# A change to a kernel

A Trainium2 kernel in raw Bass. Each change is traced through the code before it is run; then its result is given, and at the end why.

## The inputs

From the reference program:

~~~python
D_MODEL = 2048
BATCH = 1
SEQ = 256
DEPTH = 1
N_META = 16
SSM_WIDTH = D_MODEL // 2
SSM_GROUP = 16
SSM_GROUPS = SSM_WIDTH // SSM_GROUP
SSM_STATE = 64
DT_MIN = 1e-3
DT_MAX = 1e-1
HEAD_DIM = 128
N_HEADS = (D_MODEL // 2) // HEAD_DIM
N_KV_HEADS = 2
ATTN_WIDTH = N_HEADS * HEAD_DIM
KV_WIDTH = N_KV_HEADS * HEAD_DIM
WINDOW = 128
BLOCK = 128
N_BRANCH = 2
IN_COLS = SSM_WIDTH + ATTN_WIDTH + 2 * KV_WIDTH + N_BRANCH * D_MODEL
PEER_HEADS = 8
PEER_KEYS = 128
PEER_N_EXPERTS = PEER_KEYS * PEER_KEYS
PEER_QDIM = 256
PEER_TOPK = 16
PEER_TOKEN_BLOCK = 256
NORM_EPS = 1e-6
NEG_INF = -1e30
kernel_name = "hybrid_s5_swa_peer_encoder"
_drawn_inputs = setup_inputs
def setup_inputs(seed: int = 0) -> dict:
    key = jax.random.key(seed)
    ks = jax.random.split(key, 28)
    f32 = jnp.float32
    def nrm(k, shape, scale):
        return jax.random.normal(k, shape, f32) * scale
    G, P, C = SSM_GROUPS, SSM_STATE, SSM_GROUP
    n = jnp.arange(P, dtype=f32)
    return {
        "x": nrm(ks[0], (BATCH, SEQ, D_MODEL), 1.0),
        "meta_tokens": nrm(ks[1], (N_META, D_MODEL), 1.0),
        "norm_mix": 1.0 + nrm(ks[2], (DEPTH, D_MODEL), 0.05),
        "w_in": nrm(ks[3], (DEPTH, D_MODEL, IN_COLS), D_MODEL ** -0.5),
        "b_gate": nrm(ks[4], (DEPTH, N_BRANCH * D_MODEL), 0.02),
        "ssm_lam_re": -0.5 + nrm(ks[5], (DEPTH, 2, G, P), 0.01),
        "ssm_lam_im": math.pi * n + nrm(ks[6], (DEPTH, 2, G, P), 0.01),
        "ssm_log_dt": jax.random.uniform(ks[7], (DEPTH, 2, G), f32, math.log(DT_MIN), math.log(DT_MAX)),
        "ssm_b_re": nrm(ks[8], (DEPTH, 2, G, P, C), (2.0 * C) ** -0.5),
        "ssm_b_im": nrm(ks[9], (DEPTH, 2, G, P, C), (2.0 * C) ** -0.5),
        "ssm_c_re": nrm(ks[10], (DEPTH, 2, G, C, P), 0.5),
        "ssm_c_im": nrm(ks[11], (DEPTH, 2, G, C, P), 0.5),
        "ssm_d": nrm(ks[12], (DEPTH, SSM_WIDTH), 1.0),
        "ssm_w_glu": nrm(ks[13], (DEPTH, SSM_WIDTH, SSM_WIDTH), SSM_WIDTH ** -0.5),
        "ssm_b_glu": nrm(ks[14], (DEPTH, SSM_WIDTH), 0.02),
        "attn_sink": nrm(ks[15], (DEPTH, N_HEADS), 1.0),
        "w_proj_ssm": nrm(ks[16], (DEPTH, SSM_WIDTH, D_MODEL), SSM_WIDTH ** -0.5),
        "w_proj_attn": nrm(ks[17], (DEPTH, ATTN_WIDTH, D_MODEL), ATTN_WIDTH ** -0.5),
        "w_out": nrm(ks[18], (DEPTH, D_MODEL, D_MODEL), D_MODEL ** -0.5),
        "norm_ffn": 1.0 + nrm(ks[19], (DEPTH, D_MODEL), 0.05),
        "peer_w_q": nrm(ks[20], (DEPTH, D_MODEL, PEER_HEADS * PEER_QDIM), D_MODEL ** -0.5),
        "peer_k1": nrm(ks[21], (DEPTH, PEER_HEADS, PEER_KEYS, PEER_QDIM // 2), (PEER_QDIM // 2) ** -0.5),
        "peer_k2": nrm(ks[22], (DEPTH, PEER_HEADS, PEER_KEYS, PEER_QDIM // 2), (PEER_QDIM // 2) ** -0.5),
        "peer_u": nrm(ks[23], (DEPTH, PEER_N_EXPERTS, D_MODEL), D_MODEL ** -0.5),
        "peer_v": nrm(ks[24], (DEPTH, PEER_N_EXPERTS, D_MODEL), 0.5),
        "norm_final": 1.0 + nrm(ks[25], (D_MODEL,), 0.05),
    }
def setup_inputs(seed=0):
    import zlib
    import numpy as np
    out = dict(_drawn_inputs(seed))
    spreads = {}
    factors = {'b_gate': 5.237, 'ssm_lam_re': 6.799, 'ssm_b_glu': 5.101, 'attn_sink': 5.299}
    for name, (base, spread) in spreads.items():
        noise = np.random.default_rng([zlib.crc32(name.encode()), seed]).standard_normal(out[name].shape)
        drawn = base * np.exp(spread * noise) if base else spread * noise
        out[name] = __import__('jax').numpy.asarray(drawn.astype(out[name].dtype))
    for name, factor in factors.items():
        out[name] = (out[name] * factor).astype(out[name].dtype)
    return out
~~~

## The kernel

This version passes the check below. Parts that the changes do not touch are left out, as marked.

~~~python
from contextlib import ExitStack
import concourse.bass as bass
from concourse import mybir
import numpy as np
F32 = mybir.dt.float32
F32R = mybir.dt.float32r
U32 = mybir.dt.uint32
ALU = mybir.AluOpType
ACT = mybir.ActivationFunctionType
AX_X = mybir.AxisListType.X
P = 128
D = 2048
KT = D // P
META, SEQ = 16, 256
L = META + SEQ
TT = SEQ // P
SSM_W, GROUPS, GC, ST = 1024, 64, 16, 64
CT = SSM_W // P
NST = 2 * GROUPS * ST // P
SPC = NST // CT
HEADS, KVH, HD = 8, 2, 128
# ... lines 22 to 27 left out
MAGIC = 1.5 * 2.0 ** 23
TWO_PI = 6.283185
HALF_PI = float(np.pi / 2)
UV = 4
W_UK, W_V, W_Q, W_GATE, W_GLU, W_PROJ, W_OUT, W_PQ, W_END = 0, 10, 12, 20, 52, 56, 72, 88, 104
# ... lines 33 to 39 left out
NSC = 6
def build(nc, W, keys, par, bw, cw, meta, x, gffn, gfin, u_tab, v_tab, out):
    top = ExitStack()
    with top:
        def sem(name):
            return top.enter_context(nc.semaphore(name))
        def sbt(stack, name, shape, dt=F32):
            return stack.enter_context(nc.sbuf_tensor(name, shape, dt))
        def over(*tensors):
            with ExitStack() as its:
                got = [sbt(its, name, shape, F32R) for name, shape in tensors]
# ... lines 51 to 73 left out
        uP, = over(("uP", [P, 2, 2, L]))
# ... lines 75 to 77 left out
        scal = sbt(mix, "scal", [P, CT, NSC, SPC])
        scur = sbt(mix, "scur", [P, 2, NSC, SPC])
        ucur = sbt(mix, "ucur", [P, 2, L])
        bwL, = over(("bwL", [P, 2, 2, 2, P]))
        bwt = sbt(mix, "bwt", [P, 2, 2, 2, P])
        cwt = sbt(mix, "cwt", [P, 2, SPC, 2, 32])
# ... lines 84 to 86 left out
        pre.close()
        scan = ExitStack()
# ... lines 89 to 100 stand in the diff
        fresh = sbt(post, "fresh", [P, 4, SEQ])
        mL = sbt(post, "mL", [P, KT, SEQ], F32R)
        wh2 = sbt(post, "wh2", [P, 2, D], F32R)
        post.close()
# ... lines 105 to 112 stand in the diff
        hTv = hT[:, :].rearrange("p (k t) -> p k t", k=KT)
        gt = gates[:, :].rearrange("p (b k t) -> p b k t", b=2, k=KT)
        exp_ = ExitStack()
        uv = sbt(exp_, "uv", [P, UV, 2, D])
# ... lines 117 to 119 left out
        gb = sbt(exp_, "gb", [P, 2, D])
# ... lines 121 to 136 left out
        ps = top.enter_context(nc.psum_tensor("ps", [P, 8, 512], F32))
# ... lines 138 to 141 left out
        iota = col("iota")
        alibi = col("alibi").rearrange("p (b t) -> p b t", b=TT)
        def wtile(n, m, c):
            return ring[:, n % RING, :].rearrange("p (m c) -> p m c", m=m, c=c)
# ... lines 146 to 175 left out
        s_cw = [sem("s_cw0"), sem("s_cw1")]
        s_scur, s_cpl = sem("s_scur"), sem("s_cpl")
# ... lines 178 to 191 stand in the diff
        s_gel, s_sgg, s_glu, s_sig, s_ya = sem("s_gel"), sem("s_sgg"), sem("s_glu"), sem("s_sig"), sem("s_ya")
        s_ybh, s_ybl = sem("s_ybh"), sem("s_ybl")
# ... lines 194 to 208 left out
        s_dg = sem("s_dg")
        s_ex = sem("s_ex")
# ... lines 211 to 224 stand in the diff
        def _(sp):
            def load_weights(n0, i):
                for s in range(RING):
                    sp.wait_ge(s_wdone, n0 + s + 1 + RING * i)
                    sp.dma_start(ring[:, (n0 + s) % RING, :],
                                 W[bass.ds(n0 + s + RING * i, 1), :, :].rearrange("a p n -> (a p) n")
                                 ).then_inc(s_w[(n0 + s) % RING], 16)
            sp.dma_start(xs[0:META, TT, :], meta).then_inc(s_x[TT], 16)
            for t in range(TT):
                sp.dma_start(xn[:, t, :], x[t * P:(t + 1) * P, :]).then_inc(s_x[t], 16)
            sp.dma_start(prm[:, :], par).then_inc(s_par, 16)
            with sp.Fori(0, W_GATE // RING) as i:
# ... lines 237 to 243 stand in the diff
                    sp.dma_start(cwt[:, cc, :, :, :].rearrange("p i r c -> p (i r c)"),
                                 cw[bass.ds(2 * b + cc, 1), :, :].rearrange("a p n -> (a p) n")).then_inc(s_cw[cc], 16)
                    load_weights(W_GATE + 4 * cc, 2 * b)
            with sp.Fori(0, (W_PQ - W_GLU) // RING + 1) as i:
                load_weights(W_GLU, i)
            sp.wait_ge(s_hs, 4 + TT * 4)
            sp.dma_start(keyt[:, :, :, :].rearrange("p h s n -> p (h s n)"), keys).then_inc(s_key, 16)
            sp.dma_start(gb[:, 0, :], gffn).then_inc(s_gbd, 16)
            sp.dma_start(gb[:, 1, :], gfin).then_inc(s_gfd, 16)
            with sp.Fori(0, (W_END - W_PQ) // RING - 1) as i:
                load_weights(W_PQ + RING, i)
            for t in range(TT):
                for c in range(2):
                    sp.wait_ge(s_fin, 2 * t + c + 1)
                    cols = slice(c * D // 2, (c + 1) * D // 2)
                    sp.dma_start(out[t * P:(t + 1) * P, cols], xn[:, t, cols]).then_inc(s_out, 16)
# ... lines 260 to 267 stand in the diff
            pool.wait_ge(s_hL, 4 + KT)
            pool.tensor_tensor(hTv, hH[:, :, :], hL[:, :, :], ALU.add).then_inc(s_hf, 1)
            with pool.Fori(0, HEADS // RING) as i:
                for q in range(RING):
# ... lines 272 to 325 stand in the diff
                    pool.tensor_tensor(fresh[:, q, :], gated[:, q % 2, 0, :], gated[:, q % 2, 1, :], ALU.add).then_inc(s_msum, 1)
                    pool.wait_ge(s_mh, 1 + q + 4 * i)
                    pool.tensor_tensor(flat(mL[:, bass.ds(q + 4 * i, 1), :]), fresh[:, q, :],
                                       flat(mH[:, bass.ds(q + 4 * i, 1), :]), ALU.subtract).then_inc(s_mT, 1)
            for T in range(TT):
                with pool.Fori(0, PH // 2) as g:
                    for hh in range(2):
                        hd = T * PH + 2 * g + hh
                        pool.wait_ge(s_eid, hd + 1)
                        for j in range(TOPK):
                            m = hd * TOPK + j
                            s = j % UV
                            at = bass.IndirectOffsetOnAxis(ap=eid[:, hh, j:j + 1], axis=0)
                            pool.wait_ge(s_dot, m + 1)
                            pool.sem_inc(s_lone, 1)
                            pool.indirect_dma_start(uv[:, s, 0, :], None, u_tab, at).then_inc(s_u[s], 16)
                            pool.wait_ge(s_ex, m + 1)
                            pool.sem_inc(s_lone, 1)
                            pool.indirect_dma_start(uv[:, s, 1, :], None, v_tab, at).then_inc(s_vv[s], 16)
        @block.scalar
        def _(act):
            act.sem_inc(s_hT, 4)
            act.sem_inc(s_uk, 2)
            act.sem_inc(s_qT[0], 1)
            act.sem_inc(s_qT[1], 1)
            act.sem_inc(s_gs, 2)
            act.sem_inc(s_h2T, 4)
            act.sem_inc(s_qp, 2)
            act.sem_inc(s_psc, 2)
            def high(n, i=0, back=2):
# ... lines 356 to 358 left out
                nc.scalar.activation(high_slot(n), ring[:, n % RING, :], ACT.Copy).then_inc(s_high, 1)
# ... lines 360 to 375 left out
            for k in range(KT):
                act.wait_ge(s_tr, k + 1)
                nc.scalar.activation(hH[:, k, :], ps[:, k % 4, 0:L], ACT.Copy, scale=col("gmix", k, k + 1)).then_inc(s_hT, 1)
            high(1)
            for m in range(W_V):
                act.wait_ge(s_wdone, RING + m + 1)
                high(m + 2)
                nc.scalar.activation(ukT[:, m, :], ps[:, m % 2, 0:L], ACT.Copy).then_inc(s_uk, 1)
                if m == SINES:
                    act.wait_ge(s_f0, 1)
                    nc.scalar.activation(disc[:, 6, :], disc[:, 4, :], ACT.Sin, scale=TWO_PI).then_inc(s_trig0, 1)
                    nc.scalar.activation(disc[:, 7, :], disc[:, 4, :], ACT.Sin, scale=TWO_PI / 2).then_inc(s_trig0, 1)
            high(W_Q)
            for t in range(TT):
                act.wait_ge(s_vp, t + 1)
                nc.scalar.activation(vr[:, t, :], ps[:, 2 + t, 0:KVH * HD], ACT.Copy).then_inc(s_ve, 1)
            act.wait_ge(s_wdone, RING + W_Q)
            nc.scalar.activation(vm[:, :], ps[0:META, 4, 0:KVH * HD], ACT.Copy).then_inc(s_ve, 1)
            high(W_Q + 1)
            def queries(h):
# ... lines 396 to 400 left out
                if h + 2 < HEADS:
                    high(W_Q + h + 2)
            queries(0)
            for h in range(HEADS):
                for qb in range(TT):
# ... lines 406 to 409 left out
                    nc.scalar.activation(pr[:, qb, :], lg[:, qb, :], ACT.Exp, bias=sm[:, qb, 0:1],
                                         accum_out=sm[:, qb, 1:2]).then_inc(s_pe, 1)
# ... lines 412 to 438 stand in the diff
                act.wait_ge(s_bw[cc], 16 * b + 16)
# ... lines 440 to 462 stand in the diff
            for m in range(CT):
                if m % 2 == 0:
# ... lines 465 to 471 left out
                nc.scalar.activation(gates[:, m * part:(m + 1) * part], gates[:, m * part:(m + 1) * part], ACT.Sigmoid
# ... lines 473 to 475 left out
            with act.Fori(0, KT // 4) as i:
                for q in range(4):
# ... lines 478 to 480 left out
                    nc.scalar.activation(flat(mH[:, bass.ds(q + 4 * i, 1), :]), fresh[:, q, :], ACT.Copy).then_inc(s_mh, 1)
# ... lines 482 to 525 left out
            nc.scalar.activation(sct[:, PH, :], ps[:, 6, 2 * NK:4 * NK], ACT.Copy, scale=st[:, 13:14]).then_inc(s_psc, 1)
# ... lines 527 to 543 left out
            for T in range(TT):
# ... lines 545 to 555 left out
                                         accum_out=st[:, 4 + n:5 + n]).then_inc(s_fsq, 1)
                act.wait_ge(s_frt, 3 * T + 3)
# ... lines 558 to 568 stand in the diff
            dve.sem_inc(s_hs, 4)
            dve.sem_inc(s_dot, UV)
# ... lines 571 to 577 left out
            def low(n, i=0):
                dve.wait_ge(s_high, nth_high(n) + 1 + RING * i)
                nc.vector.tensor_tensor(low_ring[:, n % RING, :], ring[:, n % RING, :],
                                        high_slot(n), ALU.subtract).then_inc(s_low, 1)
# ... lines 582 to 662 left out
            def softmax_front(h, qb):
                a = 2 * h + qb
                dve.wait_ge(s_sc, a + 1)
                nc.vector.scalar_tensor_tensor(lg[:, qb, 0:L], alibi[:, qb, :], float(2.0 ** (-8.0 * (h + 1) / HEADS)),
                                               ps[:, 6 + qb, 0:L], ALU.mult, ALU.add).then_inc(s_lg, 1)
# ... lines 668 to 676 left out
            def weights_T(h, qb):
                a = 2 * h + qb
                dve.wait_ge(s_pt, a + 1)
                nc.vector.tensor_copy(pT[0:META, qb, 0:P], ps[0:META, 2 + qb, 0:P]).then_inc(s_pT, 1)
# ... lines 681 to 693 left out
                values(h, 1)
# ... lines 695 to 700 stand in the diff
                dve.wait_ge(s_scur, 2 * ct + 2)
            def inputs_low(b, cc):
                dve.wait_ge(s_inH, 2 * (2 * b + cc) + 2)
                nc.vector.tensor_tensor(uP[:, cc, 1, :], ucur[:, cc, :], uP[:, cc, 0, :], ALU.subtract).then_inc(s_inL, 1)
# ... lines 705 to 781 stand in the diff
            nc.vector.tensor_tensor(ybL[:, :, :], ybT[:, :, :], ybH[:, :, :], ALU.subtract).then_inc(s_ybl, 1)
            dve.wait_ge(s_gel, 1)
            for m in range(CT):
# ... lines 785 to 789 left out
                nc.vector.tensor_tensor(yaL[:, m, :], fresh[:, m % 4, :], yaH[:, m, :], ALU.subtract).then_inc(s_ya, 1)
                if m in (5, 6):
                    low(W_PROJ + m - 5)
# ... lines 793 to 802 left out
            for n in range(W_OUT, W_PQ):
                c, g = (n - W_OUT) // 4, (n - W_OUT) % 4
                if g == 3:
                    dve.wait_ge(s_wdone, RING + n + 1)
                    for T in range(TT):
                        nc.vector.tensor_tensor(hs2[:, T, 512 * c:512 * (c + 1)], ps[:, 2 * ((c + 1) % 2) + T, :],
                                                xn[:, T, 512 * c:512 * (c + 1)], ALU.add).then_inc(s_hs, 1)
# ... lines 810 to 828 left out
            def select(hd, hh):
# ... lines 830 to 841 left out
                def rows(ap):
# ... lines 843 to 863 left out
            def experts(T, g, last=False):
                for hh in range(2):
# ... lines 866 to 872 left out
                    for j in range(TOPK):
                        m = hd * TOPK + j
                        dve.wait_ge(s_u[j % UV], 16 * (hd * (TOPK // UV) + j // UV + 1))
                        nc.vector.tensor_tensor_reduce(uv[:, j % UV, 0, :], uv[:, j % UV, 0, :], xn[:, T, :], 1.0, 0.0,
                                                       ALU.mult, ALU.add, av[:, hh, j:j + 1]).then_inc(s_dot, 1)
# ... lines 878 to 891 left out
            for T in range(TT):
# ... lines 893 to 897 left out
                nc.vector.tensor_reduce(st[:, 10:11], st[:, 4:8], AX_X, ALU.add).then_inc(s_frt, 1)
                dve.wait_ge(s_frt, 3 * T + 2)
                nc.vector.tensor_scalar(st[:, 11:12], st[:, 10:11], 1.0 / D, EPS, ALU.mult, ALU.add).then_inc(s_frt, 1)
# ... lines 901 to 904 left out
                for c in range(2):
                    cols = slice(c * D // 2, (c + 1) * D // 2)
                    nc.vector.scalar_tensor_tensor(xn[:, T, cols], ps[:, 4 * T + 2 * c:4 * T + 2 * c + 2, :].rearrange("p b n -> p (b n)"),
                                                   st[:, 13:14], gb[:, 1, cols], ALU.mult, ALU.mult).then_inc(s_fin, 1)
# ... lines 909 to 916 stand in the diff
            def product(dst, n0, rhs, kts=KT, block0=0):
                w = wtile(n0, KT, P)
                for k in range(kts):
                    ins = nc.tensor.matmul(dst, w[:, block0 + k, :], rhs(k), start=(k == 0), stop=(k == kts - 1))
                return ins
            def split_product(dst, n0, xh, xl, ks=range(KT), block0=0, last=KT - 1):
                wh, wl = whigh(n0, KT, P), wlow(n0, KT, P)
                for k in ks:
                    nc.tensor.matmul(dst, wh[:, block0 + k, :], xh(k), start=(k == 0), stop=False)
                    nc.tensor.matmul(dst, wh[:, block0 + k, :], xl(k), start=False, stop=False)
                    ins = nc.tensor.matmul(dst, wl[:, block0 + k, :], xh(k), start=False, stop=(k == last))
# ... lines 928 to 947 left out
            for k in range(KT):
# ... lines 949 to 952 left out
                for t in range(TT + 1):
                    c = slice(META + t * P, META + (t + 1) * P) if t < TT else slice(0, P)
                    dst = ps[:, 2 + t, 0:KVH * HD]
# ... lines 956 to 980 left out
            def transposes(h, qb):
# ... lines 982 to 989 left out
                for t in range(TT):
                    ins = nc.tensor.transpose(b0[:, (t + 1) * P:(t + 2) * P], pr[:, qb, META + t * P:META + (t + 1) * P], ident)
                ins.then_inc(s_pt, 1)
            def values(h, qb):
                a = 2 * h + qb
                kv = slice(h // 4 * HD, (h // 4 + 1) * HD)
# ... lines 996 to 998 left out
                o = ps[:, 4 + qb, 0:P]
# ... lines 1000 to 1015 stand in the diff
            queries(0, 1)
            for h in range(HEADS):
# ... lines 1018 to 1021 left out
                    queries(h + 1, 0)
# ... lines 1023 to 1087 stand in the diff
                if m >= 2:
                    pe.wait_ge(s_sig, m - 1)
# ... lines 1090 to 1093 left out
            pe.wait_ge(s_gs, 2 + GATES)
            with pe.Fori(0, KT // 4) as i:
# ... lines 1096 to 1109 left out
            for c in range(4):
                pe.wait_ge(s_hs, 2 * c + 2)
                for g in range(4):
# ... lines 1113 to 1117 left out
                    for k in range(4 * g, 4 * g + 4):
                        for T in range(TT):
                            dst, rows = ps[:, 2 * ((c + 1) % 2) + T, :], slice(T * P, (T + 1) * P)
# ... lines 1121 to 1139 left out
            def peer_scores(q, pair):
                hh, half = q // 2, q % 2
# ... lines 1142 to 1200 left out
def lay_out(a):
# ... lines 1202 to 1206 left out
    def rows(w, c):
# ... lines 1208 to 1231 left out
        np.broadcast_to(np.arange(L, dtype=np.float32), (P, L)), np.eye(P, dtype=np.float32), alibi,
        np.broadcast_to(np.arange(TOPK, dtype=np.float32), (P, TOPK)), column(f("norm_ffn")[0], KT)], axis=1)
# ... lines 1234 to 1258 left out
~~~

## The check

Each version is built for the chip and then run in the instruction-level simulator with its race detector on. The run must end, and the outputs must be finite and agree with the reference within bounds. A version can fail by a data race, a semaphore race, a deadlock, NaN or inf, wrong values, a read of memory that it has not written, or a refusal by the build. The simulator fills memory that was never written with NaN and refuses most reads of bytes that still belong to an earlier tile.

## Change 1, to the kernel above

~~~diff
--- before.py
+++ after.py
@@ -89,12 +89,12 @@
         bwH = sbt(scan, "bwH", [P, 2, 2, 2, P], F32R)
         cp = sbt(scan, "cp", [P, 2, 2, SPC, 32])
         cs = sbt(scan, "cs", [P, 4, SPC, 32])
-        tb = sbt(scan, "tb", [P, 3, L])
+        tb = sbt(scan, "tb", [P, 2, 2, L])
+        rnd = sbt(scan, "rnd", [P, 2, L])
         ang = sbt(scan, "ang", [P, 2, 2, L])
-        trig = sbt(scan, "trig", [P, 4, 2, L])
+        trig = sbt(scan, "trig", [P, 2, 2, 2, L])
         pa = sbt(scan, "pa", [P, 2, 2, L])
         pb = sbt(scan, "pb", [P, 2, 2, L])
-        gin = sbt(scan, "gin", [P, 2, 2, L])
         scan.close()
         post = ExitStack()
         gated = sbt(post, "gated", [P, 2, 2, SEQ])
@@ -105,8 +105,8 @@
         mix.close()
         h2f = hs2[:, :, :].rearrange("p t d -> p (t d)")
         def in_hs2(at):
-            return h2f[:, at * 4 * L:(at + 1) * 4 * L].rearrange("p (s r t) -> p s r t", s=2, r=2)
-        gst, oc, os_ = in_hs2(0), in_hs2(1), in_hs2(2)
+            return h2f[:, at * D:(at + 1) * D].rearrange("p (s u r t) -> p s u r t", s=2, u=2, r=2)
+        oc, os_ = in_hs2(0), in_hs2(1)
         lg = yT[:, :, :].rearrange("p k t -> p (k t)")[:, 0:2 * (L + 1)].rearrange("p (s t) -> p s t", s=2)
         disc = gates[:, 3 * D:3 * D + 24 * NST].rearrange("p (k n) -> p k n", k=24)
         xs = gates[:, 0:3 * D].rearrange("p (t d) -> p t d", t=3)
@@ -178,14 +178,13 @@
         s_inH, s_inL = sem("s_inH"), sem("s_inL")
         s_cp = sem("s_cp")
         s_bu = sem("s_bu")
-        s_vl = sem("s_vl")
-        s_tb, s_abs, s_trg = sem("s_tb"), sem("s_abs"), sem("s_trg")
+        s_tb, s_abs, s_trg, s_rnd = sem("s_tb"), sem("s_abs"), sem("s_trg"), sem("s_rnd")
         s_ang = sem("s_ang")
         s_ab = sem("s_ab")
         s_gin = sem("s_gin")
         s_gst = sem("s_gst")
         s_oc, s_os = sem("s_oc"), sem("s_os")
-        s_re, s_im = sem("s_re"), sem("s_im")
+        s_re = sem("s_re")
         s_y = sem("s_y")
         s_ye = sem("s_ye")
         s_gs = sem("s_gs")
@@ -211,14 +210,20 @@
         s_lone, s_lonev = sem("s_lone"), sem("s_lonev")
         s_acc = sem("s_acc")
         s_fsq, s_frt, s_fin, s_out = (sem(n) for n in ("s_fsq", "s_frt", "s_fin", "s_out"))
-        LAG = 4
-        RPL = 2 * SPC
+        LAG = 2
+        PPL = SPC
+        PPC = SPC // 2
         gates_v = gates[:, :].rearrange("p (g t) -> p g t", g=GATES)
         SINES = 6
         block = top.enter_context(nc.Block())
         BODIES = CT // 2
         def behind(b, t, k):
-            return (b, t - k) if t >= k else (b - 1, t - k + RPL)
+            return (b, t - k) if t >= k else (b - 1, t - k + PPL)
+        def place(t):
+            return t // PPC, t % 2, t % PPC // 2
+        def units(t):
+            cc, way, jp = place(t)
+            return slice(4 * jp + way, 4 * jp + way + 3, 2)
         def flat(ap):
             return ap.rearrange("p a n -> p (a n)")
         @block.sync
@@ -237,7 +242,7 @@
                 load_weights(0, i)
             with sp.Fori(0, CT // 2) as b:
                 for cc in range(2):
-                    sp.wait_ge(s_bu, SPC * (2 * b + cc) + 8)
+                    sp.wait_ge(s_bu, PPC * (2 * b + cc) + PPC)
                     sp.dma_start(bwt[:, cc, :, :, :].rearrange("p d r s -> p (d r s)"),
                                  bw[bass.ds(2 * b + cc, 1), :, :].rearrange("a p n -> (a p) n")).then_inc(s_bw[cc], 16)
                     sp.wait_ge(s_cp, 2 * (2 * b + cc) + 2)
@@ -260,8 +265,6 @@
             sp.wait_ge(s_out, 2 * 16 * TT)
         @block.gpsimd
         def _(pool):
-            pool.sem_inc(s_cp, 4)
-            pool.sem_inc(s_os, 4)
             pool.sem_inc(s_msum, 2)
             pool.wait_ge(s_high, 1)
             pool.tensor_tensor(low_ring[:, 0, :], ring[:, 0, :], high_slot(0), ALU.subtract).then_inc(s_first, 1)
@@ -272,54 +275,6 @@
                     pool.wait_ge(s_high, nth_high(W_Q + q) + 1 + RING * i)
                     pool.tensor_tensor(low_ring[:, (W_Q + q) % RING, :], ring[:, (W_Q + q) % RING, :],
                                        wh1[:, q % 2, :], ALU.subtract).then_inc(s_lowq, 1)
-            def out_matrices(b, cc, part):
-                ct = 2 * b + cc
-                cre, cim = cwt[:, cc, :, 0, :], cwt[:, cc, :, 1, :]
-                def co(k):
-                    return scur[:, cc, k, :].rearrange("p (i o) -> p i o", o=1).broadcast_to([P, SPC, 32])
-                if part == 0:
-                    pool.wait_ge(s_scur, 2 * ct + 2)
-                    pool.wait_ge(s_cw[cc], 16 * b + 16)
-                    pool.wait_ge(s_cp, 2 * ct + 4)
-                    pool.tensor_tensor(cs[:, 0], cre, co(2), ALU.mult).then_inc(s_cpl, 1)
-                    pool.tensor_tensor(cs[:, 1], cim, co(3), ALU.mult).then_inc(s_cpl, 1)
-                elif part == 1:
-                    pool.tensor_tensor(cs[:, 2], cre, co(4), ALU.mult).then_inc(s_cpl, 1)
-                    pool.tensor_tensor(cs[:, 3], cim, co(2), ALU.mult).then_inc(s_cpl, 1)
-                else:
-                    pool.wait_ge(s_cpl, 4 * ct + 4)
-                    pool.wait_ge(s_y, SPC * ct + 8)
-                    pool.tensor_tensor(cp[:, cc, 0], cs[:, 0], cs[:, 1], ALU.subtract).then_inc(s_cp, 1)
-                    pool.tensor_tensor(cp[:, cc, 1], cs[:, 2], cs[:, 3], ALU.subtract).then_inc(s_cp, 1)
-            def turn_inputs(b, t):
-                s, n = t % 2, RPL * b + t
-                pool.wait_ge(s_ab, 2 * n + 6)
-                pool.wait_ge(s_gst, 2 * n + 2)
-                pool.tensor_tensor(gin[:, s, 0], pa[:, s, 0], pb[:, s, 0], ALU.add).then_inc(s_gin, 1)
-                pool.tensor_tensor(gin[:, s, 1], pa[:, s, 1], pb[:, s, 1], ALU.subtract).then_inc(s_gin, 1)
-            def turn_back(b, t):
-                s, n, kept = t % 2, RPL * b + t, slice(0, SEQ) if t % 2 else slice(META, L)
-                pool.wait_ge(s_gst, 2 * n + 6)
-                pool.wait_ge(s_re, n + 1)
-                pool.tensor_tensor(os_[:, s, :, 0:SEQ], trig[:, t % 4, 1:2, kept].broadcast_to([P, 2, SEQ]),
-                                   gst[:, s, :, kept], ALU.mult).then_inc(s_os, 1)
-                pool.wait_ge(s_os, n + 5)
-                pool.wait_ge(s_oc, n + 5)
-                pool.tensor_tensor(oc[:, s, 1, 0:SEQ], oc[:, s, 1, 0:SEQ], os_[:, s, 0, 0:SEQ], ALU.add).then_inc(s_im, 1)
-            def scan_body(b, first=False):
-                for t in range(RPL):
-                    if t >= 1 or not first:
-                        turn_inputs(*behind(b, t, 1))
-                    if t >= 2 or not first:
-                        turn_back(*behind(b, t, 2))
-                    if t % SPC < 3:
-                        out_matrices(b, t // SPC, t % SPC)
-            scan_body(0, first=True)
-            with pool.Fori(1, BODIES) as b:
-                scan_body(b)
-            turn_inputs(*behind(BODIES, 0, 1))
-            turn_back(*behind(BODIES, 0, 2))
-            turn_back(*behind(BODIES, 1, 2))
             with pool.Fori(0, KT // 4) as i:
                 for q in range(4):
                     pool.wait_ge(s_pm, 3 + q + 4 * i)
@@ -412,27 +367,29 @@
                     if qb == 1 and h + 1 < HEADS:
                         queries(h + 1)
             def turns(b, t):
-                n, cc = RPL * b + t, t // SPC
-                if t % SPC == 0:
+                n = PPL * b + t
+                cc = t // PPC
+                if t % PPC == 0:
                     act.wait_ge(s_scur, 2 * (2 * b + cc) + 2)
                 act.wait_ge(s_ang, n + 1)
-                nc.scalar.activation(tb[:, t % 2, :], iota, ACT.Copy, scale=scur[:, cc, 0, t % SPC:t % SPC + 1]
+                at = units(t).start
+                nc.scalar.activation(tb[:, t % 2, 0, :], iota, ACT.Copy, scale=scur[:, cc, 0, at:at + 1])
+                nc.scalar.activation(tb[:, t % 2, 1, :], iota, ACT.Copy, scale=scur[:, cc, 0, at + 2:at + 3]
                                      ).then_inc(s_tb, 1)
             def cos_sin(b, t):
-                n = RPL * b + t
+                s, n = t % 2, PPL * b + t
                 act.wait_ge(s_ang, n + 3)
                 act.wait_ge(s_oc, n + 1)
                 act.wait_ge(s_os, n + 1)
-                nc.scalar.activation(ang[:, t % 2, 1, :], ang[:, t % 2, 0, :], ACT.Abs).then_inc(s_abs, 1)
-                nc.scalar.activation(trig[:, t % 4, 1, :], ang[:, t % 2, 0, :], ACT.Sin, scale=-TWO_PI).then_inc(s_trg, 1)
+                nc.scalar.activation(trig[:, s, 0, :, :], ang[:, s, :, :], ACT.Abs).then_inc(s_abs, 1)
+                nc.scalar.activation(trig[:, s, 1, :, :], ang[:, s, :, :], ACT.Sin, scale=-TWO_PI).then_inc(s_trg, 1)
                 act.wait_ge(s_abs, n + 1)
-                nc.scalar.activation(trig[:, t % 4, 0, :], ang[:, t % 2, 1, :], ACT.Sin, scale=-TWO_PI,
+                nc.scalar.activation(trig[:, s, 0, :, :], trig[:, s, 0, :, :], ACT.Sin, scale=-TWO_PI,
                                      bias=halfpi[:, :]).then_inc(s_trg, 1)
             def gate(b, t):
-                q = t // 2
-                g = SPC * b + q
+                g = SPC * b + t
                 act.wait_ge(s_wdone, RING + W_GATE + 1 + g)
-                nc.scalar.activation(flat(gates_v[:, bass.ds(g, 1), :]), ps[:, q % 2, 0:SEQ], ACT.Identity,
+                nc.scalar.activation(flat(gates_v[:, bass.ds(g, 1), :]), ps[:, t % 2, 0:SEQ], ACT.Identity,
                                      bias=prm[:, bass.ds(COLS["bgate"][0] + g, 1)]).then_inc(s_gs, 1)
             def inputs_high(b, cc):
                 nc.scalar.activation(uP[:, cc, 0, :], ucur[:, cc, :], ACT.Copy).then_inc(s_inH, 1)
@@ -440,23 +397,23 @@
                 nc.scalar.activation(bwH[:, cc, :, :, :].rearrange("p d r s -> p (d r s)"),
                                      bwt[:, cc, :, :, :].rearrange("p d r s -> p (d r s)"), ACT.Copy).then_inc(s_inH, 1)
             def scan_body(b, first=False):
-                for t in range(RPL):
+                for t in range(PPL):
                     turns(b, t)
                     if t >= 1 or not first:
                         cos_sin(*behind(b, t, 1))
-                    if t % SPC == 0:
-                        inputs_high(b, t // SPC)
-                    if t % 2 and (t >= LAG + 2 or not first):
-                        gate(*behind(b, t, LAG + 2))
+                    if t % PPC == 0:
+                        inputs_high(b, t // PPC)
+                    if t >= LAG + 1 or not first:
+                        gate(*behind(b, t, LAG + 1))
             scan_body(0, first=True)
             with act.Fori(1, BODIES) as b:
                 scan_body(b)
             cos_sin(*behind(BODIES, 0, 1))
-            for t in range(1, LAG, 2):
-                gate(*behind(BODIES, t, LAG + 2))
+            for t in range(LAG):
+                gate(*behind(BODIES, t, LAG + 1))
             act.wait_ge(s_ye, 2 + CT)
             nc.scalar.activation(yT[:, :, :], yT[:, :, :], ACT.Gelu_apprx_tanh).then_inc(s_gel, 1)
-            gate(*behind(BODIES, LAG + 1, LAG + 2))
+            gate(*behind(BODIES, LAG, LAG + 1))
             nc.scalar.activation(ybH[:, :, :], ybT[:, :, :], ACT.Copy).then_inc(s_ybh, 1)
             act.wait_ge(s_gs, 2 + GATES)
             part = GATES * SEQ // CT
@@ -558,11 +515,11 @@
                 nc.scalar.activation(st[:, 12:13], st[:, 11:12], ACT.Sqrt).then_inc(s_fsq, 1)
         @block.vector
         def _(dve):
-            dve.sem_inc(s_ab, 4)
-            dve.sem_inc(s_gst, 4)
-            dve.sem_inc(s_oc, 4)
+            dve.sem_inc(s_cp, 4)
+            dve.sem_inc(s_ab, 2)
+            dve.sem_inc(s_oc, 2)
+            dve.sem_inc(s_os, 2)
             dve.sem_inc(s_ang, 2)
-            dve.sem_inc(s_re, 2)
             dve.sem_inc(s_ye, 2)
             dve.sem_inc(s_pm, 2)
             dve.sem_inc(s_hL, 4)
@@ -695,6 +652,7 @@
             dve.wait_ge(s_uk, 2 + W_V)
             def scalars(b, cc):
                 ct = 2 * b + cc
+                dve.wait_ge(s_ye, ct + 1)
                 nc.vector.tensor_copy(scur[:, cc].rearrange("p k i -> p (k i)"),
                                       scal[:, bass.ds(ct, 1), :, :].rearrange("p a k i -> p (a k i)")).then_inc(s_scur, 1)
                 nc.vector.tensor_copy(ucur[:, cc, :], flat(ukT[:, bass.ds(ct, 1), :])).then_inc(s_scur, 1)
@@ -705,77 +663,110 @@
                 nc.vector.tensor_tensor(bwL[:, cc, :, :, :].rearrange("p d r s -> p (d r s)"),
                                         bwt[:, cc, :, :, :].rearrange("p d r s -> p (d r s)"),
                                         bwH[:, cc, :, :, :].rearrange("p d r s -> p (d r s)"), ALU.subtract).then_inc(s_inL, 1)
+            def out_matrices(b, cc, part):
+                ct = 2 * b + cc
+                cre, cim = cwt[:, cc, :, 0, :], cwt[:, cc, :, 1, :]
+                def co(k):
+                    return scur[:, cc, k, :].rearrange("p (i o) -> p i o", o=1).broadcast_to([P, SPC, 32])
+                if part == 0:
+                    dve.wait_ge(s_cw[cc], 16 * b + 16)
+                    dve.wait_ge(s_cp, 2 * ct + 4)
+                    nc.vector.tensor_tensor(cs[:, 0], cre, co(2), ALU.mult).then_inc(s_cpl, 1)
+                    nc.vector.tensor_tensor(cs[:, 1], cim, co(3), ALU.mult).then_inc(s_cpl, 1)
+                elif part == 1:
+                    nc.vector.tensor_tensor(cs[:, 2], cre, co(4), ALU.mult).then_inc(s_cpl, 1)
+                    nc.vector.tensor_tensor(cs[:, 3], cim, co(2), ALU.mult).then_inc(s_cpl, 1)
+                else:
+                    dve.wait_ge(s_cpl, 4 * ct + 4)
+                    dve.wait_ge(s_y, PPC * ct + PPC)
+                    nc.vector.tensor_tensor(cp[:, cc, 0], cs[:, 0], cs[:, 1], ALU.subtract).then_inc(s_cp, 1)
+                    nc.vector.tensor_tensor(cp[:, cc, 1], cs[:, 2], cs[:, 3], ALU.subtract).then_inc(s_cp, 1)
             def angles(b, t):
-                s, n = t % 2, RPL * b + t
+                s, n = t % 2, PPL * b + t
                 dve.wait_ge(s_ang, n + 2)
-                nc.vector.tensor_scalar(tb[:, 2, :], iota, scur[:, t // SPC, 0, t % SPC:t % SPC + 1], MAGIC,
-                                        ALU.mult, ALU.add).then_inc(s_vl, 1)
-                dve.wait_ge(s_vl, n + 1)
                 dve.wait_ge(s_tb, n + 1)
-                nc.vector.scalar_tensor_tensor(ang[:, s, 0, :], tb[:, 2, :], MAGIC, tb[:, s, :],
+                nc.vector.tensor_scalar(rnd[:, :, :], tb[:, s, :, :], MAGIC, None, ALU.add).then_inc(s_rnd, 1)
+                dve.wait_ge(s_rnd, n + 1)
+                nc.vector.scalar_tensor_tensor(ang[:, s, :, :], rnd[:, :, :], MAGIC, tb[:, s, :, :],
                                                ALU.subtract, ALU.subtract).then_inc(s_ang, 1)
             def input_products(b, t):
-                s, n = t % 2, RPL * b + t
+                s, n = t % 2, PPL * b + t
                 dve.wait_ge(s_trg, 2 * n + 2)
-                dve.wait_ge(s_bu, n + 17)
-                bu = ps[:, 2 + 2 * s:4 + 2 * s, 0:L]
-                cos = trig[:, t % 4, 0:1, :].broadcast_to([P, 2, L])
-                nc.vector.tensor_tensor(pa[:, s], bu, cos, ALU.mult).then_inc(s_ab, 1)
-                sin = trig[:, t % 4, 1:2, :].broadcast_to([P, 2, L])
-                nc.vector.tensor_tensor(pb[:, s], ps[:, 3 + 2 * s:1 + 2 * s:-1, 0:L], sin, ALU.mult).then_inc(s_ab, 1)
+                dve.wait_ge(s_bu, n + 1 + PPL)
+                dve.wait_ge(s_os, n + 2)
+                bu = ps[:, 2:6, 0:L].rearrange("p (u r) t -> p u r t", u=2)
+                def turn(k):
+                    return trig[:, s, k, :, :].rearrange("p u (o t) -> p u o t", o=1).broadcast_to([P, 2, 2, L])
+                nc.vector.tensor_tensor(pa[:, :, :, :], bu, turn(0), ALU.mult).then_inc(s_ab, 1)
+                nc.vector.tensor_tensor(pb[:, :, :, :], bu[:, :, ::-1, :], turn(1), ALU.mult).then_inc(s_ab, 1)
+            def turned_inputs(b, t):
+                n = PPL * b + t
+                dve.wait_ge(s_ab, 2 * n + 4)
+                nc.vector.tensor_tensor(pa[:, :, 0, :], pa[:, :, 0, :], pb[:, :, 0, :], ALU.add).then_inc(s_gin, 1)
+                nc.vector.tensor_tensor(pa[:, :, 1, :], pa[:, :, 1, :], pb[:, :, 1, :], ALU.subtract).then_inc(s_gin, 1)
             def scans(b, t):
-                s, n = t % 2, RPL * b + t
-                dve.wait_ge(s_gin, 2 * n + 2)
+                n, cc = PPL * b + t, t // PPC
+                at = units(t).start
+                for k in range(2):
+                    dve.wait_ge(s_gin, 2 * n + 1 + k)
+                    for u in range(2):
+                        r = scur[:, cc, 1, at + 2 * u:at + 2 * u + 1].broadcast_to([P, L])
+                        nc.vector.tensor_tensor_scan(pa[:, u, k, :], r, pa[:, u, k, :], 0.0, ALU.mult, ALU.add
+                                                     ).then_inc(s_gst, 1)
+            def turned_back(b, t):
+                s, n, kept = t % 2, PPL * b + t, slice(0, SEQ) if t % 2 else slice(META, L)
+                dve.wait_ge(s_gst, 4 * n + 4)
+                dve.wait_ge(s_y, n - 1 + PPL)
+                def turn(k):
+                    return trig[:, s, k, :, kept].rearrange("p u (o t) -> p u o t", o=1).broadcast_to([P, 2, 2, SEQ])
+                nc.vector.tensor_tensor(oc[:, s], turn(0), pa[:, :, :, kept], ALU.mult).then_inc(s_oc, 1)
+                nc.vector.tensor_tensor(os_[:, s], turn(1), pa[:, :, :, kept], ALU.mult).then_inc(s_os, 1)
+            def real_parts(b, t):
+                s, n = t % 2, PPL * b + t
+                dve.wait_ge(s_oc, n + 3)
                 dve.wait_ge(s_os, n + 3)
-                r = scur[:, t // SPC, 1, t % SPC:t % SPC + 1].broadcast_to([P, L])
-                for k in range(2):
-                    nc.vector.tensor_tensor_scan(gst[:, s, k, :], r, gin[:, s, k, :], 0.0, ALU.mult, ALU.add
-                                                 ).then_inc(s_gst, 1)
-            def cos_products(b, t):
-                s, n, kept = t % 2, RPL * b + t, slice(0, SEQ) if t % 2 else slice(META, L)
-                dve.wait_ge(s_gst, 2 * n + 6)
-                dve.wait_ge(s_y, n + 15)
-                nc.vector.tensor_tensor(oc[:, s, :, 0:SEQ], trig[:, t % 4, 0:1, kept].broadcast_to([P, 2, SEQ]),
-                                        gst[:, s, :, kept], ALU.mult).then_inc(s_oc, 1)
-            def real_parts(b, t):
-                s, n = t % 2, RPL * b + t
-                dve.wait_ge(s_oc, n + 5)
-                dve.wait_ge(s_os, n + 5)
-                nc.vector.tensor_tensor(oc[:, s, 0, 0:SEQ], oc[:, s, 0, 0:SEQ], os_[:, s, 1, 0:SEQ], ALU.subtract
+                nc.vector.tensor_tensor(oc[:, s, :, 0, :], oc[:, s, :, 0, :], os_[:, s, :, 1, :], ALU.subtract
                                         ).then_inc(s_re, 1)
             def take_y(b, cc):
                 ct = 2 * b + cc
-                dve.wait_ge(s_y, SPC * ct + SPC + 16)
+                dve.wait_ge(s_y, PPC * ct + PPC + PPL)
                 nc.vector.scalar_tensor_tensor(flat(yT[:, bass.ds(ct, 1), :]), ucur[:, cc, META:L],
                                                scur[:, cc, 5, 0:1], ps[:, 6 + cc, 0:SEQ], ALU.mult, ALU.add
                                                ).then_inc(s_ye, 1)
+            def pair(b, t, first=False):
+                if t >= 2 or not first:
+                    input_products(*behind(b, t, 2))
+                if t >= 3 or not first:
+                    real_parts(*behind(b, t, 3))
+                if t >= 2 or not first:
+                    turned_inputs(*behind(b, t, 2))
+                    scans(*behind(b, t, 2))
             def scan_body(b, first=False):
-                for t in range(RPL):
-                    if t % SPC == 0:
-                        scalars(b, t // SPC)
-                    angles(b, t)
-                    if t >= 1 or not first:
-                        input_products(*behind(b, t, 1))
-                    if t % SPC == 0:
-                        inputs_low(b, t // SPC)
+                for t in range(PPL):
+                    if t % PPC == 0:
+                        scalars(b, t // PPC)
+                        if first and t == 0:
+                            angles(b, t)
+                            inputs_low(b, 0)
+                    pair(b, t, first)
+                    if t == PPL - 1:
+                        take_y(b, 0)
+                    if t == PPC - 1 and not first:
+                        take_y(b - 1, 1)
+                    if not (first and t == 0):
+                        angles(b, t)
                     if t >= 2 or not first:
-                        scans(*behind(b, t, 2))
-                    if t >= 3 or not first:
-                        real_parts(*behind(b, t, 3))
-                    if t >= 2 or not first:
-                        cos_products(*behind(b, t, 2))
-                    if t == SPC + 4:
-                        take_y(b, 0)
-                    if t == 4 and not first:
-                        take_y(b - 1, 1)
+                        turned_back(*behind(b, t, 2))
+                    if t % PPC == 0 and not (first and t == 0):
+                        inputs_low(b, t // PPC)
+                    if t % PPC < 3:
+                        out_matrices(b, t // PPC, t % PPC)
             scan_body(0, first=True)
             with dve.Fori(1, BODIES) as b:
                 scan_body(b)
-            input_products(*behind(BODIES, 0, 1))
             for t in range(2):
-                scans(*behind(BODIES, t, 2))
-                real_parts(*behind(BODIES, t, 3))
-                cos_products(*behind(BODIES, t, 2))
+                pair(BODIES, t)
+                turned_back(*behind(BODIES, t, 2))
             real_parts(*behind(BODIES, 2, 3))
             take_y(BODIES - 1, 1)
             dve.wait_ge(s_ybh, 1)
@@ -909,8 +900,8 @@
         @block.tensor
         def _(pe):
             pe.sem_inc(s_wdone, RING)
-            pe.sem_inc(s_bu, 16)
-            pe.sem_inc(s_y, 16)
+            pe.sem_inc(s_bu, PPL)
+            pe.sem_inc(s_y, PPL)
             pe.sem_inc(s_ex, UV)
             def weights_in(n0, i=0):
                 pe.wait_ge(s_w[n0 % RING], 16 * (n0 // RING + 1) + 16 * i)
@@ -1000,16 +991,15 @@
                 nc.tensor.matmul(o, vr[:, 0, kv], pT[:, qb, P:2 * P], start=True, stop=False)
                 nc.tensor.matmul(o, vr[:, 1, kv], pT[:, qb, 2 * P:3 * P], start=False, stop=False)
                 nc.tensor.matmul(o, vm[:, kv], pT[0:META, qb, 0:P], start=False, stop=True).then_inc(s_av, 1)
-            def half_gate(b, t):
-                q = t // 2
-                if t % 2 == 0:
-                    weights_in(W_GATE + q, 2 * b)
-                    pe.wait_ge(s_gs, SPC * b + q + 1)
-                w = wtile(W_GATE + q, KT, P)
-                for k in range(8 * (t % 2), 8 * (t % 2) + 8):
-                    ins = nc.tensor.matmul(ps[:, q % 2, 0:SEQ], w[:, k, :], hTv[:, k, META:L],
+            def half_gate(b, t, half):
+                if half == 0:
+                    weights_in(W_GATE + t, 2 * b)
+                    pe.wait_ge(s_gs, SPC * b + t + 1)
+                w = wtile(W_GATE + t, KT, P)
+                for k in range(8 * half, 8 * half + 8):
+                    ins = nc.tensor.matmul(ps[:, t % 2, 0:SEQ], w[:, k, :], hTv[:, k, META:L],
                                            start=(k == 0), stop=(k == KT - 1))
-                if t % 2:
+                if half:
                     ins.then_inc(s_wdone, 1)
             pe.wait_ge(s_uk, 2 + W_V)
             queries(0, 0)
@@ -1023,65 +1013,72 @@
                 else:
                     pe.wait_ge(s_qT[0], HEADS // 2 + 1)
                     pe.wait_ge(s_hf, 1)
-                    half_gate(0, 0)
+                    half_gate(0, 0, 0)
                 transposes(h, 0)
                 scores(h, 1)
                 if h + 1 < HEADS:
                     queries(h + 1, 1)
                 else:
-                    half_gate(0, 1)
+                    half_gate(0, 0, 1)
                 values(h, 0)
                 transposes(h, 1)
             values(HEADS - 1, 1)
             pe.wait_ge(s_yb, 2 * HEADS)
             pe.wait_ge(s_pT, 4 * HEADS)
             def state_inputs(b, t):
-                s, n, cc, j, way = t % 2, RPL * b + t, t // SPC, t % SPC // 2, t % 2
-                if t % SPC == 0:
+                n = PPL * b + t
+                cc, way, jp = place(t)
+                if t % PPC == 0:
                     pe.wait_ge(s_inL, 2 * (2 * b + cc) + 2)
                 pe.wait_ge(s_ab, 2 * n + 2)
-                rows = slice(32 * j, 32 * j + 32)
-                uh, ul = uP[rows, cc, 0, :], uP[rows, cc, 1, :]
-                if way:
-                    uh, ul = uh[:, L - 1::-1], ul[:, L - 1::-1]
                 for r in range(2):
-                    dst, high, low = ps[:, 2 + 2 * s + r, 0:L], bwH[rows, cc, way, r, :], bwL[rows, cc, way, r, :]
-                    nc.tensor.matmul(dst, high, uh, start=True, stop=False)
-                    nc.tensor.matmul(dst, high, ul, start=False, stop=False)
-                    ins = nc.tensor.matmul(dst, low, uh, start=False, stop=True)
+                    for part in range(3):
+                        for u in range(2):
+                            rows = slice(32 * (2 * jp + u), 32 * (2 * jp + u) + 32)
+                            w = (bwL if part == 2 else bwH)[rows, cc, way, r, :]
+                            x = uP[rows, cc, part % 2, :]
+                            if way:
+                                x = x[:, L - 1::-1]
+                            ins = nc.tensor.matmul(ps[:, 2 + 2 * u + r, 0:L], w, x, start=(part == 0), stop=(part == 2))
                 ins.then_inc(s_bu, 1)
             def state_outputs(b, t):
-                s, n, cc, i = t % 2, RPL * b + t, t // SPC, t % SPC
-                j, way = i // 2, i % 2
-                pe.wait_ge(s_re, n + 3)
-                pe.wait_ge(s_im, n + 1)
-                if i == 0:
+                s, n = t % 2, PPL * b + t
+                cc, way, jp = place(t)
+                pe.wait_ge(s_re, n + 1)
+                if t % PPC == 0:
                     pe.wait_ge(s_cp, 2 * (2 * b + cc) + 6)
                     pe.wait_ge(s_ye, 2 * b + cc + 1)
-                for k in range(2):
-                    rhs = oc[:, s, k, SEQ - 1::-1] if way else oc[:, s, k, 0:SEQ]
-                    ins = nc.tensor.matmul(ps[32 * j:32 * j + 32, 6 + cc, 0:SEQ], cp[:, cc, k, i, :], rhs,
-                                           start=(way == 0 and k == 0), stop=(way == 1 and k == 1))
+                for k, got in enumerate((oc[:, s, :, 0, :], oc[:, s, :, 1, :], os_[:, s, :, 0, :])):
+                    for u in range(2):
+                        j = 2 * jp + u
+                        rhs = got[:, u, SEQ - 1::-1] if way else got[:, u, :]
+                        ins = nc.tensor.matmul(ps[32 * j:32 * j + 32, 6 + cc, 0:SEQ], cp[:, cc, min(k, 1), 2 * j + way, :], rhs,
+                                               start=(way == 0 and k == 0), stop=(way == 1 and k == 2))
                 ins.then_inc(s_y, 1)
             def scan_body(b, first=False):
-                for t in range(RPL):
-                    if t >= LAG + 2 or not first:
-                        half_gate(*behind(b, t, LAG))
-                    if t % SPC:
-                        state_inputs(b, t)
+                for t in range(PPL):
+                    gated_now = t >= LAG + 1 or not first
+                    if gated_now:
+                        half_gate(*behind(b, t, LAG), 0)
+                    if t >= 1 or not first:
+                        state_inputs(*behind(b, t, 1))
                     if t >= 3 or not first:
                         state_outputs(*behind(b, t, 3))
-                    if t % SPC == 0:
-                        state_inputs(b, t)
+                    if gated_now:
+                        half_gate(*behind(b, t, LAG), 1)
             scan_body(0, first=True)
             with pe.Fori(1, BODIES) as b:
                 scan_body(b)
-            for t in range(LAG):
-                half_gate(*behind(BODIES, t, LAG))
-                if t < 3:
-                    state_outputs(*behind(BODIES, t, 3))
+            for t in range(3):
+                if t < LAG:
+                    half_gate(*behind(BODIES, t, LAG), 0)
+                if t == 0:
+                    state_inputs(*behind(BODIES, 0, 1))
+                state_outputs(*behind(BODIES, t, 3))
+                if t < LAG:
+                    half_gate(*behind(BODIES, t, LAG), 1)
             pe.wait_ge(s_gel, 1)
-            pe.wait_ge(s_ab, 4 + 2 * NST)
+            pe.wait_ge(s_ab, 2 + NST)
             for m in range(CT):
                 if m % 2 == 0:
                     weights_in(W_GLU + m // 2)
~~~

### Trace

1. Hunks in order.
 - Scan buffers: `tb` becomes [P,2,2,L], `rnd` is new, `trig` is [P,2,2,2,L], `gin` goes.
 - `in_hs2` has two regions of D; `gst` goes.
 - `s_vl` and `s_im` go; `s_rnd` comes.
 - LAG is 2; PPL=8, PPC=4; `place` and `units` are new.
 - The bwt load waits on a new `s_bu` count.
 - Pool loses its initial increments and its scan work.
 - ACT: `turns`, `cos_sin`, `gate` and the tail run by pairs.
 - DVE: new initial increments, all scan arithmetic, a `s_ye` wait in `scalars`.
 - PE: `half_gate`, `state_inputs`, `state_outputs`, the drain, and the final `s_ab` count.

2. Sizes. NST=64, CT=8, SPC=8, BODIES=4, so there are 32 pairs of 64 states. `units(t)` starts at 4jp+way and steps 2: t=0 gives 0,2; t=1 gives 1,3; t=2 gives 4,6; t=3 gives 5,7. With j=2jp+u this is 2j+way, the old index. Old floats for tb, ang, trig, pa, pb, gin: 816+1088+2176+3*1088=7344. New, with rnd: 1088+544+1088+2176+2*1088=7072. The scan stack shrinks. Each hs2 region is 2*2*2*256=2048, and two fill the 4096 of hs2 exactly. The old views ended at 3264; whether another view uses the tail is not printed.

3. ACT `turns`: is `tb[t%2]` free? `s_ang` starts at 2, so `wait_ge(s_ang, n+1)` means angles n-2 ended. Only the second copy increments `s_tb`. Could angles read the first copy early? Both are on ScalarE, whose queue the Trainium skill calls strict FIFO, with increments firing at completion. The page does not spell out that copy 1 has landed when copy 2 increments, so a small residue stays here.

4. `angles`: `rnd` is single. `s_ang >= n+2` means angles n-1 has read it; `s_rnd >= n+1` orders the reread. `ang[s]` was read by cos_sin n-2; at iteration t, input_products(t-2) already waited `s_trg >= 2(t-2)+2`. The value (rnd-MAGIC)-tb is the same range reduction, within half a turn.

5. `cos_sin`: abs is now stored in trig[s,0] and the second Sin works in place after `act.wait_ge(s_abs, n + 1)`. The trig slots halve from four to two: slot s was last read by turned_back n-2, and `s_oc >= n+1`, `s_os >= n+1` with initial 2 mean exactly n-1 pairs, 0 to n-2, are done.

6. Products. `bu` covers banks 2 to 5, u by r; `s_bu` starts at 8, so n+1+PPL is pair n itself. The reversed r puts im·sin in pb[...,0], so add and subtract match the old `gin`. Each operation has one PSUM input and at most three free dimensions, which fits three 3-D patterns. Is pa overwritten while turned_back n-1 reads it? `s_os >= n+2` closes the os_ read. The oc read was issued just before on the same engine, so only its place ahead of the os_ product in the FIFO covers it. pb's readers were waited through `s_gin` in `scans`.

7. Scans in place: `s_gin` 2n+1+k names the right half each time; four scans per pair give `s_gst` 4n+4. Each pa[:,u,k] is input and output at the same addresses, element by element. r uses unit at+2u, matching its angle.

8. turned_back and outputs. `s_y` starts at 8, and n-1+8 means outputs 0 to n-2 ended, freeing slot s of oc and os_. `state_outputs` waits `s_re >= n+1` (initial now 0); real_parts n waited both oc and os_. The third product adds cp[1]·os_[re], equal to the old oc[im]+os_[re]. Start falls at way 0, k 0 on quadrant j, stop at way 1, k 2; the two u go to different quadrants.

9. state_inputs: u selects the row tile and bank 2+2u+r. The skill forbids two row tiles in one bank at once; here u=0 has banks 2,3 and u=1 has 4,5. `s_ab >= 2n+2` means pair n-1 was read first. The final 2+NST=66 equals 2+64.

10. Removed Pool waits: post-scan Pool work starts at `pool.wait_ge(s_pm, 3 + q + 4 * i)`. The initial 2 is not enough, so a real DVE increment is needed, after DVE's scan. ACT's gelu waits s_ye 10, after the last take_y, which waited s_y=40, that is all 32 pairs. So reuse of the scan area follows the scan.

11. Refills. scur/ucur: `s_ye >= ct+1` with initial 2 means take_y ct-2 ended; take_y(b,0) is at t=7 and take_y(b-1,1) at t=3, each before its `scalars`. The last scan using the old scur is at t+2, earlier still. bwt: 4ct+4-8 pairs is all of chunk ct-2. cwt: s_cp 2ct+2 is matrices of ct-2. cp: s_y 4ct+4 is outputs of ct-2. cs is covered by s_cp 2ct+4.

12. Deadlock? DVE iteration t needs PE iteration t-1, ACT iteration t-1 and only `turns(t)`. PE t-1 needs DVE t-1 (products t-3, real_parts t-4) and gate t-5. ACT t needs angles t-1, turned_back t-3 and gate t-3 from PE t-1. No cycle. At t=4, scalars precedes turns, inputs_high follows, then inputs_low; PE uses that chunk one iteration later. At b=0,t=0 angles and inputs_low come without products. Weights: gates 8b+4 to 8b+7 need gate 8b+3, done on PE at t=5; loading bw(b+1,0) then has room.

13. Ends. First body: gate 0 is done in attention, gate 1 at t=3. Drain: DVE handles 30, 31 and real_parts 29, 30, 31; PE gates 30, 31, input 31, outputs 29 to 31; ACT gates 29, 30, then 31 after gelu. Gelu needs no ACT gate 31, and no wait on it precedes PE's last output. Bank reuse: gate g waits s_gs g+1, meaning gate g-2 was read.

14. Semaphore owners: s_cp, s_os, s_ab and s_oc now take both initial and later increments from DVE; s_bu and s_y from PE. No wait has two producing engines.

15. Weighing: no certain fault appears. The riskiest new access is single-buffered pa, closed by `dve.wait_ge(s_os, n + 2)`; the residues are the uncounted first `tb` copy and the unseen hs2 tail. A pass is forecast, with a data race as the next most likely outcome.

Verdict before the run: it passes the check (chance of passing: 80 in 100).

### Result

The version passed the check. It also gave the right result on a Trainium2 chip.

## Why change 1 passed

A near version failed with a data race:

~~~text
RaceCondition: Single-core race (core 0)
WRITE(scur) without proper synchronization with prior op READ(scur) which is DVE instruction #340, but this WRITE is only synchronized with DVE instructions through #336.
Prior Instruction I-3211 : DVE TensorScalarPtr wait:S[s_y]>=12 out=[dt.float32@yT_set:[[2048, 128], [1, 256]]] in=[dt.float32@ucur_set+16:[[544, 128], [1, 256]], dt.float32@scur_set+40:[[96, 128], [1, 1]], dt.float32@ps_set+3072:[[4096, 128], [1, 256]]] op0=AluOpType.mult reverse0=False op1=AluOpType.add reverse1=False apply_transpose=False is_tensor_scalar_addr=False is_scalar_tensor_tensor=True is_tensor_tensor_scan=False negate_second_output=False  update:S[s_ye]++1
[cut]
~~~

From that version to this one:

~~~diff
--- before.py
+++ after.py
@@ -179,5 +179,4 @@
         s_cp = sem("s_cp")
         s_bu = sem("s_bu")
-        s_vl = sem("s_vl")
         s_tb, s_abs, s_trg, s_rnd = sem("s_tb"), sem("s_abs"), sem("s_trg"), sem("s_rnd")
         s_ang = sem("s_ang")
@@ -654,4 +653,5 @@
             def scalars(b, cc):
                 ct = 2 * b + cc
+                dve.wait_ge(s_ye, ct + 1)
                 nc.vector.tensor_copy(scur[:, cc].rearrange("p k i -> p (k i)"),
                                       scal[:, bass.ds(ct, 1), :, :].rearrange("p a k i -> p (a k i)")).then_inc(s_scur, 1)
@@ -750,4 +750,8 @@
                             inputs_low(b, 0)
                     pair(b, t, first)
+                    if t == PPL - 1:
+                        take_y(b, 0)
+                    if t == PPC - 1 and not first:
+                        take_y(b - 1, 1)
                     if not (first and t == 0):
                         angles(b, t)
@@ -758,8 +762,4 @@
                     if t % PPC < 3:
                         out_matrices(b, t // PPC, t % PPC)
-                    if t == PPL - 1:
-                        take_y(b, 0)
-                    if t == PPC - 1 and not first:
-                        take_y(b - 1, 1)
             scan_body(0, first=True)
             with dve.Fori(1, BODIES) as b:
~~~

The place that broke in the near version is the refill of `scur` and `ucur` in `scalars`: `take_y` reads the same slot last. The near version's message shows it. The prior read waits `S[s_y]>=12`, which is 4ct+12 for ct=0, so it is `take_y(0, 0)` reading `scur[:, 0, 5, 0:1]`. The write is likely the copy of `scalars(1, 0)`, ct=2. There `take_y(b, 0)` closed t=7 and `scalars` opened the next t=0, so the write was ordered only through #336, short of #340.

The message supplies the rule: the checker does not take issue order on DVE as synchronization. Now `dve.wait_ge(s_ye, ct + 1)` decides it: `s_ye` starts at 2, so ct=2 needs 3, which `take_y(0, 0)` delivers. The `ucur` copy stands behind the same wait.

`take_y` also moved ahead of `angles`, whose `dve.wait_ge(s_rnd, n + 1)` follows on the same engine. That alone would likely order it as well (not run). In the kernel before, `take_y` at t=12 and t=4 was followed by later `angles` with `dve.wait_ge(s_vl, n + 1)` before the refill.

The new wait cannot stall for ever: pair 3 leaves PE at t=6, before `take_y(b, 0)` at t=7, and pair 7 at the next body's t=2, before t=3.

The trace in hindsight. The forecast was right. Step 11 decided it: it found the `s_ye` count and placed each `take_y` before its `scalars`. Step 15 ranked `pa` as riskiest, while the near run broke at `scur`.

One wording in step 12 is false: "and only `turns(t)`". When t is a multiple of 4, `inputs_low` also needs `inputs_high` from the same ACT iteration, as that step itself says later; still no cycle follows. Step 1's "Pool loses its initial increments" is too wide: those of `s_cp` and `s_os` go, while `pool.sem_inc(s_msum, 2)` stays.

Step 10's reading of `s_pm` and step 12's weight count rest on left-out lines (the later `s_pm` increments and the value of RING).

The pass settles, for this checker, step 3's first `tb` copy, step 6's `oc` read of `pa` and step 2's hs2 tail. The chip run gave the right result, which does not prove an order.

To carry over. When a change moves the last read of a small reused buffer next to its refill on the same engine, check that an explicit drain stands between them, or that a wait before the refill counts that read or a later compute instruction of that engine; issue order did not satisfy this checker.
